# A change to a kernel

A Trainium2 kernel in Tile. Each change is traced through the code before it is run; then its result is given, and at the end why.

## The inputs

From the reference program:

~~~python
D_MODEL = 1024
BATCH = 1
SEQ = 256
DEPTH = 1
N_META = 16
BLOCK = 128
PAD_FRONT = BLOCK - N_META
HEAD_DIM = 64
FOX_HEADS = 8
SWA_Q_HEADS = 8
SWA_KV_HEADS = 2
WINDOW = 128
N_BUCKETS = 32
MAX_DISTANCE = 128
D_FF = 2816
EPS = 1e-6
NEG = -1e30
FORGET_BIAS_INIT = 2.0
FOX_W = FOX_HEADS * HEAD_DIM
SWA_QW = SWA_Q_HEADS * HEAD_DIM
SWA_KVW = SWA_KV_HEADS * HEAD_DIM
D_IN = 3 * FOX_W + FOX_HEADS + SWA_QW + 2 * SWA_KVW + 2 * D_MODEL
DEPTH_2 = 2
N_MIXERS = 2
N_A = (DEPTH_2 + 1) // 2
N_B = DEPTH_2 // 2
CHUNK = 128
A_WIDTH = D_MODEL
A_GROUPS = 8
A_GROUP_DIM = A_WIDTH // A_GROUPS
N_HEADS = 8
HEAD_DIM_2 = D_MODEL // N_HEADS // 2
V_HEAD_DIM = 2 * HEAD_DIM_2
QK_WIDTH = N_HEADS * 2 * HEAD_DIM_2
V_WIDTH = N_HEADS * V_HEAD_DIM
Q_BLOCK = 128
ROT_DIM = HEAD_DIM_2 // 4
ROPE_THETA = 500000.0
D_FF_2 = 4 * D_MODEL
PLE_DIM = 256
MAX_POS_OFFSET = 4096
RMS_EPS = 1e-6
LN_EPS = 1e-5
SUBLN_EPS = 1e-5
_drawn_inputs = setup_inputs
def setup_inputs(seed=0):
    out = dict(first_inputs(seed))
    for name, value in second_inputs(seed + 1).items():
        if name != "x":
            out[name + "_2"] = value
    return out
def setup_inputs(seed=0):
    import zlib
    import numpy as np
    out = dict(_drawn_inputs(seed))
    spreads = {}
    factors = {'forget_bias': 28.88,
     'fox_q_norm': 3.124,
     'fox_k_norm': 3.106,
     'swa_q_norm': 5.824,
     'swa_k_norm': 6.53,
     'swa_sinks': 8.0,
     'g_ple_pre_2': 4.957,
     'a_ln_g_2': 3.549,
     'a_ln_b_2': 7.77,
     'b_lam_q1_2': 8.0,
     'b_lam_k1_2': 4.471,
     'b_lam_q2_2': 8.0,
     'b_subln_g_2': 2.701,
     'ple_b_gate_2': 25.636}
    for name, (base, spread) in spreads.items():
        noise = np.random.default_rng([zlib.crc32(name.encode()), seed]).standard_normal(out[name].shape)
        drawn = base * np.exp(spread * noise) if base else spread * noise
        out[name] = __import__('jax').numpy.asarray(drawn.astype(out[name].dtype))
    for name, factor in factors.items():
        out[name] = (out[name] * factor).astype(out[name].dtype)
    return out
~~~

## The kernel

This version passes the check below. Parts that the changes do not touch are left out, as marked.

~~~python
import math
from collections import deque
from contextlib import ExitStack
import numpy as np
import concourse.bass as bass
import concourse.tile as tile
from concourse import mybir
from concourse._compat import with_exitstack
F32 = mybir.dt.float32
F32R = mybir.dt.float32r
I32 = mybir.dt.int32
ACT = mybir.ActivationFunctionType
ALU = mybir.AluOpType
PSUM = bass.MemoryType.PSUM
D = 1024
KD = 8
T = 272
M0 = 16
S = 256
FF = 22
FF2 = 32
NEG = -1e30
EPS = 1e-6
LAMBDA_INIT = 0.8 - 0.6 * math.exp(-0.3 * 1)
OH0 = 271
OH1 = 383
OHL = OH0 + OH1
TOK3 = [(0, 128), (128, 128), (256, 16)]
TOK2 = [(0, 128), (128, 128)]
PC = {}
# ... lines 31 to 47 left out
CC = {"ident": 0, "ones": 128, "bones": 256, "mask": 258, "tril": 530, "invf": 658, "sgn": 659, "end": 660}
# ... lines 49 to 66 left out
    def bucket(d):
        n = max(d, 0)
        if n < 16:
            return n
        v = np.log(np.float32(n) / np.float32(16)) / np.float32(math.log(8.0)) * np.float32(16)
        return min(16 + int(v), 31)
# ... lines 73 to 80 left out
def kernel_body(ctx, tc, hT_in, w_in_all, par_in, cst_in, oh_in, tab_in, pT_in, pos_in,
                           ln_in, wsT_in, out, plan, upto=99):
    nc = tc.nc
    PEe, V, A, G = nc.tensor, nc.vector, nc.scalar, nc.gpsimd
    perm = ctx.enter_context(tc.tile_pool(name="perm", bufs=1))
    wst_p = ctx.enter_context(tc.tile_pool(name="wst", bufs=1))
    whl_p = ctx.enter_context(tc.tile_pool(name="whl", bufs=1))
    big = ctx.enter_context(tc.tile_pool(name="big", bufs=1))
    tmp = ctx.enter_context(tc.tile_pool(name="tmp", bufs=2))
    ps_p = ctx.enter_context(tc.tile_pool(name="ps", bufs=1, space=PSUM))
    drm = ctx.enter_context(tc.tile_pool(name="drm", bufs=1, space=bass.MemoryType.DRAM))
    LOOK, NST = 3, 4
# ... lines 93 to 95 left out
    def parts(n):
        return [slice(i * 1024 // n, (i + 1) * 1024 // n) for i in range(n)]
    def load(u, n=1):
        if u >= n_units:
            return
        t = wst_p.tile([128, 1024], F32, name="ws", tag="ws", bufs=NST)
        for c in parts(n):
            nc.sync.dma_start(out=t[:, c], in_=w_in_all[u * 128:(u + 1) * 128, c])
        stage[u] = t
    def prep_hi(u, n=1):
        if u < n_units:
            h = whl_p.tile([128, 1024], F32R, name="wh", tag="wh", bufs=LOOK + 3)
            for c in parts(n):
                A.activation(out=h[:, c], in_=stage[u][:, c], func=ACT.Copy)
            whi[u] = h
    def prep_lo(u, n=1):
        if u < n_units:
            l = whl_p.tile([128, 1024], F32R, name="wl", tag="wl", bufs=LOOK + 2)
            s = stage.pop(u)
            for c in parts(n):
                V.tensor_tensor(out=l[:, c], in0=s[:, c], in1=whi[u][:, c].bitcast(F32), op=ALU.subtract)
            wlo[u] = l
            load(u + NST)
    def ahead():
        prep_hi(st["u"] + 1)
        prep_lo(st["u"])
        st["u"] += 1
    def need(u):
        while st["u"] <= u + LOOK:
            ahead()
    side = []
    def start(gen):
        s = [0, gen, False]
        side.append(s)
        return s
    def step(s):
        try:
            s[0] = next(s[1])
            if s[0] is None:
                s[0] = 1
        except StopIteration:
            s[2] = True
            side.remove(s)
    def pump():
        for s in list(side):
            s[0] -= 1
            if s[0] <= 0 and not s[2]:
                step(s)
    def drain(s=None):
        if s is None:
            while side:
                for x in list(side):
                    if not x[2]:
                        step(x)
        else:
            while not s[2]:
                step(s)
    def block(name, k, m, n=1):
        pump()
        b = st["b"]
        st["b"] += n
        for i in range(n):
            plan.append((name, k, m + i))
        u, o = divmod(b, 8)
        need(u)
        return whi[u][:, o * 128:(o + n) * 128], wlo[u][:, o * 128:(o + n) * 128]
    def mm3(ps, wh, wl, xh, xl, first, last):
        PEe.matmul(ps, lhsT=wh, rhs=xh, start=first, stop=False)
        PEe.matmul(ps, lhsT=wh, rhs=xl, start=False, stop=False)
        PEe.matmul(ps, lhsT=wl, rhs=xh, start=False, stop=last)
    def mmps():
        return ps_p.tile([128, 512], F32, name="mm", tag="mm", bufs=4)
    def aux(tag):
        return ps_p.tile([128, 512], F32, name="x" + tag, tag="x" + tag, bufs=2 if tag == "o" else 1)
    def gemm(name, groups, K, rhs, ncol, evac):
        for g in groups:
            ps = [mmps() if i < 4 else aux("o") for i in range(len(g))]
            for k in range(K):
                xh, xl = rhs(k)
                for i, m in enumerate(g):
                    wh, wl = block(name, k, m)
                    mm3(ps[i][:, 0:ncol], wh, wl, xh, xl, k == 0, k == K - 1)
            stages = [evac(m, ps[i][:, 0:ncol]) or [] for i, m in enumerate(g)]
            for j in range(max(len(x) for x in stages)):
                for x in stages:
                    if j < len(x):
                        x[j]()
    def slot(i, shape, dt, name):
        return big.tile(shape, dt, name=name, tag=f"slot{i}")
    def tt(shape, name, dt=F32, bufs=2):
        return tmp.tile(shape, dt, name=name, tag=name, bufs=bufs)
    def ta(shape, name):
        return tmp.tile(shape, F32, name=name, tag="ring", bufs=6)
    cst = perm.tile([128, CC["end"]], F32, name="cst")
    par = perm.tile([128, PC["end"]], F32, name="par")
    hT = perm.tile([128, KD, T], F32, name="hT")
    xt = {}
    def C(name, n, p=128):
        return cst[0:p, CC[name]:CC[name] + n]
    def P(name, j=0, n=1, p=128):
        return par[0:p, PC[name] + j:PC[name] + j + n]
# ... lines 197 to 205 left out
    for u in range(3, NST):
        load(u)
    ident = C("ident", 128)
    ones = C("ones", 128)
    nhalf = perm.tile([128, 32], F32, name="nhalf")
    G.memset(nhalf, -0.5)
    def split_x(src, gcol, hi, lo):
        A.activation(out=hi, in_=src, func=ACT.Copy, scale=gcol)
        V.scalar_tensor_tensor(out=lo, in0=src, scalar=gcol, in1=hi.bitcast(F32), op0=ALU.mult, op1=ALU.subtract)
    def split(src, hi, lo):
        A.activation(out=hi, in_=src, func=ACT.Copy)
        V.tensor_tensor(out=lo, in0=src, in1=hi.bitcast(F32), op=ALU.subtract)
    class Sq:
        def __init__(self, ncol):
            self.n, self.ncol, self.s = 0, ncol, []
        def square(self, src):
            s = tt([128, self.ncol], "acc" if self.n == 0 else "sq", bufs=2 if self.n == 0 else 4)
            A.activation(out=s, in_=src, func=ACT.Square)
            if self.n == 0:
                self.acc = s
            self.s.append(s)
            self.last = s
            self.n += 1
        def accum(self, i):
            if 0 < i < 7:
                V.tensor_tensor(out=self.acc, in0=self.acc, in1=self.s[i], op=ALU.add)
        def add(self, src):
            self.square(src)
            self.accum(self.n - 1)
    res = {}
    def norm_gen(sq, ncol, eps, waits, copy=True):
        toks = TOK3 if ncol == T else TOK2
        if waits[0]:
            yield waits[0]
        sa, sb = aux("t"), aux("s")
        st = [sa[:, 0:1], sb[:, 0:1], sb[:, 1:2]]
        def stat(b, src, first, last):
            c0, n = toks[b]
            PEe.matmul(st[b][0:n], lhsT=src[:, c0:c0 + n], rhs=ones[:, 0:1], start=first, stop=last)
        stat(0, sq.acc, True, False)
        stat(1, sq.acc, True, False)
        if waits[1]:
            yield waits[1]
        r = tt([128, 4], "r")
        stat(0, sq.last, False, True)
        stat(1, sq.last, False, True)
        if ncol == T:
            stat(2, sq.acc, True, False)
            stat(2, sq.last, False, True)
        for b, (c0, n) in enumerate(toks):
            V.tensor_scalar(out=r[0:n, b:b + 1], in0=st[b][0:n], scalar1=1.0 / D, scalar2=eps, op0=ALU.mult, op1=ALU.add)
        G.tensor_tensor(out=r[:, 0:2], in0=r[:, 0:2], in1=nhalf[:, 0:2], op=ALU.pow)
        if ncol == T:
            G.tensor_tensor(out=r[0:16, 2:3], in0=r[0:16, 2:3], in1=nhalf[0:16, 0:1], op=ALU.pow)
        res["r"] = r
        if waits[2]:
            yield waits[2]
        rp = aux("t")
        for b, (c0, n) in enumerate(toks):
            PEe.matmul(rp[:, c0:c0 + n], lhsT=r[0:n, b:b + 1].to_broadcast([n, 128]), rhs=ident[0:n, 0:n], start=True, stop=True)
        res["Rp"] = rp
        if copy:
            R = tt([128, T], "R")
            A.activation(out=R[:, 0:ncol], in_=rp[:, 0:ncol], func=ACT.Copy)
            res["R"] = R
    def new_x():
        xt["h"] = big.tile([128, KD, T], F32R, name="xh", tag="xh")
        xt["l"] = big.tile([128, KD, T], F32R, name="xl", tag="xl")
    def xr(c0, ncol):
        h, l = xt["h"], xt["l"]
        return lambda k: (h[:, k, c0:c0 + ncol], l[:, k, c0:c0 + ncol])
    def resid(c0, gnext, sq):
        def f(m, ps):
            h = hT[:, m, c0:]
            V.scalar_tensor_tensor(out=h, in0=ps, scalar=0.5, in1=h, op0=ALU.mult, op1=ALU.add)
            split_x(h, P(gnext, m), xt["h"][:, m, c0:], xt["l"][:, m, c0:])
            sq.add(h)
        return f
    def finish(c0=M0):
        for k in range(KD):
            nc.sync.dma_start(out=out[k * 128:(k + 1) * 128, :], in_=hT[:, k, c0:c0 + S])
    sch = ctx.enter_context(tc.manual_schedule())
    new_x()
    sq = Sq(T)
    def first_x(k):
        split_x(hT[:, k], P("ffn1_norm", k), xt["h"][:, k], xt["l"][:, k])
    first_x(0)
    prep_hi(0, 2)
# ... lines 294 to 306 left out
    def swiglu(tag, ncol, sq, gnext, after):
        c0 = T - ncol
        rg = start(norm_gen(sq, ncol, EPS, (42, 1, 4)))
        per = 7 if ncol == T else 8
        ah = [slot(i, [128, per, ncol], F32R, "ah") for i in range((FF + per - 1) // per)]
        al = [slot(4 + i, [128, per, ncol], F32R, "al") for i in range((FF + per - 1) // per)]
        pend = {}
        def evac(m, ps):
            drain(rg)
            R = res["R"][:, 0:ncol]
            t = ta([128, T], "t")[:, 0:ncol]
            V.tensor_tensor(out=t, in0=ps, in1=R, op=ALU.mult)
            if m < FF:
                pend[m] = t
                return [lambda: A.activation(out=t, in_=t, func=ACT.Silu)]
            j = m - FF
            def product():
                V.tensor_tensor(out=t, in0=t, in1=pend.pop(j), op=ALU.mult)
            return [lambda: None, product, lambda: split(t, ah[j // per][:, j % per], al[j // per][:, j % per])]
        gemm(tag + "_w_in", [[0, FF, 1, FF + 1, 2, FF + 2]] + [[m] for j in range(3, FF) for m in (j, FF + j)],
             KD, xr(c0, ncol), ncol, evac)
        after()
        new_x()
        sq2 = Sq(ncol)
        gemm(tag + "_w_out", [[m] for m in range(KD)], FF,
             lambda k: (ah[k // per][:, k % per], al[k // per][:, k % per]), ncol, resid(c0, gnext, sq2))
        return sq2
    ebd = drm.tile([8, OHL], F32, name="ebd")
    ebr = drm.tile([128, 8 * OHL], F32, name="ebr")
    def bias_vectors():
        oh = big.tile([33, OHL], F32, name="oh", tag="f")
        tab = tmp.tile([33, 8], F32, name="tab", tag="tab", bufs=1)
        G.memset(tab[32:33, :], NEG)
        G.dma_start(out=oh, in_=oh_in)
        G.dma_start(out=tab[0:32, :], in_=tab_in)
        lq = tt([64, 2], "lq", bufs=1)
        V.tensor_tensor(out=lq, in0=P("lam_q", 0, 2, 64), in1=P("lam_k", 0, 2, 64), op=ALU.mult)
        yield 24
        e = big.tile([8, OHL], F32, name="eb", tag="ep")
        for c0, n in ((0, OH0), (OH0, OH1)):
            ps = aux("t")
            PEe.matmul(ps[0:8, 0:n], lhsT=tab, rhs=oh[:, c0:c0 + n], start=True, stop=True)
            A.activation(out=e[:, c0:c0 + n], in_=ps[0:8, 0:n], func=ACT.Copy)
            yield 3
        G.dma_start(out=ebd, in_=e)
        G.dma_start(out=ebr, in_=bass.AP(ebd.tensor, ebd.offset, [[0, 128], [1, 8 * OHL]]))
        ps = aux("t")
        PEe.matmul(ps[:, 0:2], lhsT=ones[0:64, :], rhs=lq, start=True, stop=True)
        yield 3
        le = tt([128, 2], "le", bufs=1)
        A.activation(out=le, in_=ps[:, 0:2], func=ACT.Exp)
        yield 8
        lam = perm.tile([128, 2], F32, name="lam")
        V.tensor_tensor(out=lam[:, 0:1], in0=le[:, 0:1], in1=le[:, 1:2], op=ALU.subtract)
        V.tensor_scalar(out=lam[:, 0:1], in0=lam[:, 0:1], scalar1=LAMBDA_INIT, scalar2=None, op0=ALU.add)
        V.tensor_scalar(out=lam[:, 1:2], in0=P("subln_g"), scalar1=1.0 - LAMBDA_INIT, scalar2=None, op0=ALU.mult)
        rot["lam"], rot["g"] = lam[:, 0:1], lam[:, 1:2]
    rot = {}
    sq = swiglu("ffn1", T, sq, "mix_norm", lambda: start(bias_vectors()))
    if upto == 1:
        return finish()
    idr = perm.tile([16, 16], F32R, name="idr")
    V.tensor_copy(out=idr, in_=ident[0:16, 0:16])
    sel = perm.tile([16, 1024], F32R, name="sel")
    V.tensor_copy(out=sel.rearrange("p (c j) -> p c j", j=64), in_=ident[0:16, 0:16].unsqueeze(2).to_broadcast([16, 16, 64]))
    gq = perm.tile([128, 2], F32, name="gq")
    V.tensor_scalar(out=gq[:, 0:1], in0=P("fox_q_norm"), scalar1=0.125, scalar2=None, op0=ALU.mult)
    V.tensor_scalar(out=gq[:, 1:2], in0=P("swa_q_norm"), scalar1=0.125, scalar2=None, op0=ALU.mult)
    nsink = perm.tile([128, 8], F32, name="nsink")
    V.tensor_scalar(out=nsink, in0=P("swa_sinks", 0, 8), scalar1=-1.0, scalar2=None, op0=ALU.mult)
    wfa = perm.tile([128, 2, 64], F32R, name="wfa")
    split(P("w_fa", 0, 64), wfa[:, 0], wfa[:, 1])
    def mixer(sq, gnext):
        rg = start(norm_gen(sq, T, EPS, (24, 2, 5)))
        x = xr(0, T)
        xs = xr(M0, S)
        s0 = big.tile([128, 1744], F32, name="s0", tag="slot0")
# ... lines 384 to 389 left out
        of = slot(5, [128, 2, 4, S], F32R, "of")
        osw = slot(6, [128, 2, 4, S], F32R, "osw")
        sb = [slot(7, [128, 4, 416], F32, "sb"), big.tile([128, 4, 416], F32, name="sbf", tag="f")]
        qbn = big.tile([128, 4, T], F32, name="qbn", tag="ep")
        hnk = big.tile([16, 4, T], F32R, name="hnk", tag="pT")
        nck = hnk[0:8, 2:4]
        def evac_R(ps, out):
            V.tensor_tensor(out=out, in0=ps, in1=res["R"][:, T - ps.shape[1]:], op=ALU.mult)
        class HeadNorm:
            def __init__(self):
                self.dst, self.g, self.sp = [], [], None
            def add(self, ps, dst, gcol):
                drain(rg)
                evac_R(ps, dst)
                s = ta([128, T], "hsq")
                A.activation(out=s, in_=dst, func=ACT.Square)
                self.dst.append(dst)
                self.g.append(gcol)
                return start(self.stat(len(self.dst) - 1, s))
            def stat(self, i, s):
                yield 3 + 2 * (i % 4)
                if self.sp is None:
                    self.sp = aux("s")
                for b, (c0, n) in enumerate(TOK3):
                    o = self.rows * b + 2 * i
                    PEe.matmul(self.sp[0:n, o:o + 2], lhsT=s[:, c0:c0 + n], rhs=C("bones", 2), start=True, stop=True)
# ... lines 416 to 477 left out
        def v_gen(raw, dst, c0):
            yield 3
            pv = aux("t")
            for b, (t0, n) in enumerate(TOK3):
                PEe.transpose(pv[0:n, 128 * b:128 * b + 128], raw[:, t0:t0 + n], ident)
            A.activation(out=dst[:, 0:2, c0:c0 + 128], in_=pv[:, 0:256].rearrange("p (b c) -> p b c", b=2), func=ACT.Copy)
            A.activation(out=dst[0:16, 2, c0:c0 + 128], in_=pv[0:16, 256:384], func=ACT.Copy)
        def evac_v(dst):
            def f(m, ps):
                raw = big.tile([128, T], F32, name="raw", tag="sin" if m % 2 else "cos")
                evac_R(ps, raw)
                start(v_gen(raw, dst, 128 * m))
            return f
# ... lines 491 to 536 left out
        def at_b(i):
            p, mx = hs[i]
            V.reciprocal(out=mx[:, 4:6], in_=mx[:, 2:4])
            for b, (o0, l) in enumerate(((0, 144), (145, 272))):
                V.tensor_scalar(out=p[:, o0:o0 + l], in0=p[:, o0:o0 + l], scalar1=mx[:, 4 + b:5 + b], scalar2=None,
                                op0=ALU.mult)
            hs[i] = p
        def at_c(i):
# ... lines 545 to 555 left out
            t = big.tile([128, 384], F32, name="pt", tag="pt" if i % 2 else "praw")
# ... lines 557 to 560 left out
        def at_e(i):
            h, r, q, k, v, bias, o, t, j = heads[i]
            pt, pc, po = hs.pop(i)
            o0, o1 = po[r, 0:128], po[r, 128:256]
            PEe.matmul(o0, lhsT=v[:, 0], rhs=pt[:, 0:128], start=True, stop=False)
            PEe.matmul(o0, lhsT=v[0:16, 1], rhs=pc[:, 0:128], start=False, stop=True)
            PEe.matmul(o1, lhsT=v[:, 0], rhs=pt[:, 128:256], start=True, stop=False)
            PEe.matmul(o1, lhsT=v[:, 1], rhs=pt[:, 256:384], start=False, stop=False)
            PEe.matmul(o1, lhsT=v[0:16, 2], rhs=pc[:, 128:256], start=False, stop=True)
            if j:
                split(po[:, 0:256], o[:, 0, t], o[:, 1, t])
        def attn_gen():
            at_a(0)
# ... lines 574 to 586 left out
        def evac_gate(g):
            def f(m, ps):
                t = tt([128, T], "t")[:, 0:S]
                evac_R(ps, t)
                A.activation(out=gate[g][:, m], in_=t, func=ACT.Tanh, scale=0.5)
            return f
        gemm("wga", [[m] for m in range(KD)], KD, xs, S, evac_gate(0))
        gemm("wgb", [[m] for m in range(KD)], KD, xs, S, evac_gate(1))
        yh = slot(0, [128, KD, S], F32R, "yh")
        yl = slot(1, [128, KD, S], F32R, "yl")
        yf = slot(2, [128, KD, S], F32, "yf")
        def evac_f(m, ps):
            V.scalar_tensor_tensor(out=yf[:, m], in0=gate[0][:, m], scalar=1.0, in1=ps, op0=ALU.add, op1=ALU.mult)
        def evac_s(m, ps):
            t = tt([128, T], "t")[:, 0:S]
            V.scalar_tensor_tensor(out=t, in0=gate[1][:, m], scalar=1.0, in1=ps, op0=ALU.add, op1=ALU.mult)
            V.tensor_tensor(out=t, in0=t, in1=yf[:, m], op=ALU.add)
            split(t, yh[:, m], yl[:, m])
        singles = [[m] for m in range(KD)]
        gemm("wbf", singles, 4, lambda k: (of[:, 0, k], of[:, 1, k]), S, evac_f)
        drain()
        gemm("wbs", singles, 4, lambda k: (osw[:, 0, k], osw[:, 1, k]), S, evac_s)
        new_x()
        sq2 = Sq(S)
        gemm("w_out", [[0, 1, 2, 3], [4], [5], [6], [7]], KD, lambda k: (yh[:, k], yl[:, k]), S, resid(M0, gnext, sq2))
        return sq2
    sq = mixer(sq, "ffn2_norm")
# ... lines 614 to 616 left out
    def late_loads():
        w = big.tile([128, 2, KD, 128], F32, name="wsb", tag="slot3")
        g = slot(7, [128, 2, D], F32, "lnb")
        G.dma_start(out=w[:, 0], in_=wsT_in.rearrange("p (g t) -> p g t", g=KD))
        G.dma_start(out=w[:, 1], in_=bass.AP(ln_in.tensor, ln_in.offset + 2 * D, [[0, 128], [128, KD], [1, 128]]))
        G.dma_start(out=g, in_=bass.AP(ln_in.tensor, ln_in.offset, [[0, 128], [D, 2], [1, D]]))
        V.tensor_tensor(out=w[:, 0], in0=w[:, 0], in1=C("tril", 128).unsqueeze(1).to_broadcast([128, KD, 128]), op=ALU.mult)
        pi = big.tile([128, S], I32, name="posi", tag="sin")
        G.dma_start(out=pi, in_=bass.AP(pos_in.tensor, pos_in.offset, [[0, 128], [1, S]]))
        late["pos"] = pi
        late["ws"], late["bs"], late["ln"] = w[:, 0], w[:, 1], g
    sq = swiglu("ffn2", S, sq, ("g_mix_pre", 0), late_loads)
    if upto == 3:
        return finish()
    FIRST4 = [[0, 1, 2, 3]] + [[m] for m in range(4, KD)]
    FIRST6 = [[0, 1, 2, 3, 4, 5]] + [[m] for m in range(6, KD)]
    hs_ = hT[:, :, M0:]
    class Post:
        def __init__(self, gpost):
            self.g = gpost
            self.f = big.tile([128, KD, S], F32, name="f", tag="f")
            self.sq = Sq(S)
        def evac(self, m, ps):
            self.sq.add(ps)
            A.activation(out=self.f[:, m], in_=ps, func=ACT.Copy, scale=P(self.g, m))
        def finish(self, gnext, filler=None):
            rg = start(norm_gen(self.sq, S, EPS, (1, 2, 3) if filler else (0, 0, 0), False))
            if filler:
                filler()
            drain(rg)
            R = res["Rp"][:, 0:S]
            if not gnext:
                for m in range(0, KD, 2):
                    t = slot(m // 2, [128, 2, S], F32, "t2")
                    h = hs_[:, m:m + 2]
                    V.tensor_tensor(out=t, in0=self.f[:, m:m + 2], in1=R.unsqueeze(1).to_broadcast([128, 2, S]), op=ALU.mult)
                    V.tensor_tensor(out=h, in0=h, in1=t, op=ALU.add)
                    nc.sync.dma_start(out=out[m * 128:(m + 2) * 128, :].rearrange("(a p) t -> p a t", p=128), in_=h)
                return None
            new_x()
            sq2 = Sq(S)
            for m in range(KD + 1):
                if m < KD:
                    t = tt([128, T], "t")[:, 0:S]
                    h = hs_[:, m]
                    V.tensor_tensor(out=t, in0=self.f[:, m], in1=R, op=ALU.mult)
                    V.tensor_tensor(out=h, in0=h, in1=t, op=ALU.add)
                    A.activation(out=xt["h"][:, m, M0:], in_=h, func=ACT.Copy, scale=P(gnext, m))
                    sq2.square(h)
                if m:
                    i = m - 1
                    V.scalar_tensor_tensor(out=xt["l"][:, i, M0:], in0=hs_[:, i], scalar=P(gnext, i),
                                           in1=xt["h"][:, i, M0:].bitcast(F32), op0=ALU.mult, op1=ALU.subtract)
                    sq2.accum(i)
                    if m in (3, 5, 7):
                        ahead()
            return sq2
    def proj_tokens(name, m0, evac, rg):
        h, l = xt["h"], xt["l"]
        ps = {(f, b): mmps() for f in range(2) for b in range(2)}
        for k in range(KD):
            for f in range(2):
                wh, wl = block(name, k, m0 + 4 * f, 4)
                for b in range(2):
                    c = slice(M0 + 128 * b, M0 + 128 * b + 128)
                    xh, xl, o = h[:, k, c], l[:, k, c], ps[f, b]
                    PEe.matmul(o, lhsT=xh, rhs=wh, start=k == 0, stop=False)
                    PEe.matmul(o, lhsT=xh, rhs=wl, start=False, stop=False)
                    PEe.matmul(o, lhsT=xl, rhs=wh, start=False, stop=k == KD - 1)
        drain(rg)
        for b in range(2):
            for f in range(2):
                evac(b, f, ps[f, b])
    pl = {}
    def ple_load(i):
        raw = big.tile([128, 2, S], F32, name="praw", tag="praw")
        G.dma_start(out=raw, in_=pT_in[:, i * 2 * S:(i + 1) * 2 * S].rearrange("p (k t) -> p k t", k=2))
        pl["p"] = big.tile([128, 2, 2, S], F32R, name="pT", tag="pT")
        split(raw, pl["p"][:, 0], pl["p"][:, 1])
        pl["e"] = big.tile([128, KD, S], F32, name="ep", tag="ep")
    def ple_proj(i, ms):
        def evac(m, ps):
            A.activation(out=pl["e"][:, m], in_=ps, func=ACT.Copy)
        gemm(("proj", i), [[m] for m in ms], 2, lambda k: (pl["p"][:, 0, k], pl["p"][:, 1, k]), S, evac)
    def ple(i, sq, gnext):
        rg = start(norm_gen(sq, S, EPS, (29, 1, 4)))
        po = Post(("g_ple_post", i))
        def evac(m, ps):
            drain(rg)
            t = ta([128, T], "t")[:, 0:S]
            V.tensor_tensor(out=t, in0=ps, in1=res["R"][:, 0:S], op=ALU.mult)
            def product():
                V.tensor_tensor(out=t, in0=t, in1=pl["e"][:, m], op=ALU.mult)
                po.sq.square(t)
            def keep():
                A.activation(out=po.f[:, m], in_=t, func=ACT.Copy, scale=P(("g_ple_post", i), m))
                po.sq.accum(m)
            return [lambda: A.activation(out=t, in_=t, func=ACT.Sigmoid, bias=P(("ple_b_gate", i), m)), product, keep]
        gemm(("pgate", i), FIRST4, KD, xr(M0, S), S, evac)
        return po.finish(gnext)
    def sqrelu(i, sq, after):
        rg = start(norm_gen(sq, S, EPS, (43, 1, 4)))
        ah = [slot(j, [128, 8, S], F32R, "rh") for j in range(4)]
        al = [slot(4 + j, [128, 8, S], F32R, "rl") for j in range(4)]
        def evac(m, ps):
            drain(rg)
            t = ta([128, T], "t")[:, 0:S]
            V.scalar_tensor_tensor(out=t, in0=ps, scalar=0.0, in1=res["R"][:, 0:S], op0=ALU.max, op1=ALU.mult)
            return [lambda: A.activation(out=t, in_=t, func=ACT.Square),
                    lambda: split(t, ah[m // 8][:, m % 8], al[m // 8][:, m % 8])]
        gemm(("up", i), [[0, 1, 2, 3, 4, 5]] + [[m] for m in range(6, FF2)], KD, xr(M0, S), S, evac)
        after()
        po = Post(("g_ffn_post", i))
        gemm(("down", i), [[m] for m in range(KD)], FF2, lambda k: (ah[k // 8][:, k % 8], al[k // 8][:, k % 8]), S, po.evac)
        return po.finish(("g_ple_pre", i), lambda: ple_proj(i, range(4, 8)))
    def gmlp(sq):
        rg = start(norm_gen(sq, S, EPS, (15, 1, 1)))
        v = slot(1, [128, 2, D], F32, "gv")
        u = slot(0, [128, KD, S], F32, "gu")
        yh = slot(2, [128, KD, S], F32R, "gyh")
        yl = slot(4, [128, KD, S], F32R, "gyl")
        ws, bs, ln = late["ws"], late["bs"], late["ln"]
        def evac_v(b, f, ps):
            A.activation(out=v[:, b, 512 * f:512 * f + 512], in_=ps, func=ACT.Gelu_apprx_tanh, scale=res["r"][:, b:b + 1])
        proj_tokens("a_w_in", 8, evac_v, rg)
        def layernorm():
            yield 2
            for b in range(2):
                st6 = tt([128, 2, 6], "bst")
                for f in range(2):
                    V.bn_stats(out=st6[:, f], in_=v[:, b, 512 * f:512 * f + 512])
                mv = tt([128, 4], "mv")
                V.bn_aggr(out=mv[:, 0:2], in_=st6)
                V.tensor_scalar(out=mv[:, 2:3], in0=mv[:, 1:2], scalar1=1e-5, scalar2=None, op0=ALU.add)
                G.tensor_tensor(out=mv[:, 2:3], in0=mv[:, 2:3], in1=nhalf[:, 0:1], op=ALU.pow)
                yield 3
                V.tensor_scalar(out=v[:, b], in0=v[:, b], scalar1=mv[:, 0:1], scalar2=mv[:, 2:3], op0=ALU.subtract, op1=ALU.mult)
                yield 3
                V.tensor_tensor(out=v[:, b], in0=v[:, b], in1=ln[:, 0], op=ALU.mult)
                yield 3
                V.tensor_tensor(out=v[:, b], in0=v[:, b], in1=ln[:, 1], op=ALU.add)
                yield 3
        lg = start(layernorm())
        def spatial(g):
            ps = aux("o")
            for b in range(2):
                PEe.matmul(ps[:, 128 * b:128 * b + 128], lhsT=v[:, b, 128 * g:128 * g + 128], rhs=ws[:, g], start=True, stop=True)
            t = ta([128, T], "s")[:, 0:S]
            V.tensor_tensor(out=t.rearrange("p (b c) -> p b c", b=2), in0=ps[:, 0:S].rearrange("p (b c) -> p b c", b=2),
                            in1=bs[:, g].unsqueeze(1).to_broadcast([128, 2, 128]), op=ALU.add)
            V.tensor_tensor(out=t, in0=t, in1=u[:, g], op=ALU.mult)
            split(t, yh[:, g], yl[:, g])
        def evac_u(m, ps):
            t = tt([128, T], "t")[:, 0:S]
            V.tensor_tensor(out=t, in0=ps, in1=res["R"][:, 0:S], op=ALU.mult)
            A.activation(out=u[:, m], in_=t, func=ACT.Gelu_apprx_tanh)
            if m >= 5:
                drain(lg)
                spatial(m - 5)
        gemm("a_w_in", [[m] for m in range(KD)], KD, xr(M0, S), S, evac_u)
        for g in range(3, KD):
            spatial(g)
        po = Post(("g_mix_post", 0))
        gemm("a_w_out", FIRST4, KD, lambda k: (yh[:, k], yl[:, k]), S, po.evac)
        ple_load(0)
        return po.finish(("g_ffn_pre", 0), lambda: ple_proj(0, range(4)))
    sq = gmlp(sq)
    if upto == 4:
        return finish()
    def rotary_tables():
        pi = late["pos"]
        a, n, t = ta([128, S], "ra"), ta([128, S], "rn"), ta([128, S], "rt")
        yield 6
        V.tensor_copy(out=a, in_=pi)
        cos = big.tile([128, S], F32, name="cos", tag="cos")
        sin = big.tile([128, S], F32, name="sin", tag="sin")
        V.tensor_scalar(out=a, in0=a, scalar1=C("invf", 1), scalar2=None, op0=ALU.mult)
        V.tensor_scalar(out=n, in0=a, scalar1=1.0 / (2 * math.pi), scalar2=12582912.0, op0=ALU.mult, op1=ALU.add)
        V.tensor_scalar(out=n, in0=n, scalar1=12582912.0, scalar2=None, op0=ALU.subtract)
        yield 6
        c1 = 6.28125
        c2 = float(np.float32(round((2 * math.pi - c1) * 2 ** 20) / 2 ** 20))
        c3 = 2 * math.pi - c1 - c2
        for cc in (c1, c2, c3):
            V.scalar_tensor_tensor(out=a, in0=n, scalar=-cc, in1=a, op0=ALU.mult, op1=ALU.add)
        V.tensor_scalar(out=a, in0=a, scalar1=3.1415925, scalar2=-3.1415925, op0=ALU.min, op1=ALU.max)
        yield 6
        A.activation(out=sin, in_=a, func=ACT.Sin)
        A.activation(out=t, in_=a, func=ACT.Sin, scale=0.5)
        yield 6
        V.tensor_tensor(out=t, in0=t, in1=t, op=ALU.mult)
        V.tensor_scalar(out=cos, in0=t, scalar1=-2.0, scalar2=1.0, op0=ALU.mult, op1=ALU.add)
        V.tensor_scalar(out=sin, in0=sin, scalar1=C("sgn", 1), scalar2=None, op0=ALU.mult)
        rot["c"], rot["s"] = cos, sin
    sq = sqrelu(0, sq, lambda: start(rotary_tables()))
    if upto == 5:
        return finish()
    sq = ple(0, sq, ("g_mix_pre", 1))
    if upto == 6:
        return finish()
    def diff(sq):
        rg = start(norm_gen(sq, S, EPS, (15, 1, 1)))
        v = slot(0, [128, 2, D], F32, "dv")
        oh_ = slot(1, [128, KD, S], F32R, "doh")
        ol_ = slot(2, [128, KD, S], F32R, "dol")
        def evac_v(b, f, ps):
            A.activation(out=v[:, b, 512 * f:512 * f + 512], in_=ps, func=ACT.Copy, scale=res["r"][:, b:b + 1])
        proj_tokens("qkv", 16, evac_v, rg)
        R = res["R"][:, 0:S]
        rc, rs = rot["c"], rot["s"]
        V.tensor_tensor(out=rc, in0=rc, in1=R, op=ALU.mult)
        V.tensor_tensor(out=rs, in0=rs, in1=R, op=ALU.mult)
        swap = list(range(8, 16)) + list(range(8)) + list(range(16, 32))
        def dt(i, shape, name):
            return big.tile(shape, F32, name=name, tag=f"slot{i}")
        work = [dt(3 + j, [128, 2048], "dw") for j in range(2)]
        qk = {}
        def evac_qk(m, ps):
            h, kind = m % 8, m // 8
            w = work[h % 2]
            d = w[:, 256 * kind:256 * kind + 256]
            t = tt([128, T], "t")[:, 0:S]
            V.stream_shuffle(out=t, in_=ps, mask=swap)
            V.tensor_tensor(out=d, in0=ps, in1=rc, op=ALU.mult)
            V.tensor_tensor(out=t, in0=t, in1=rs, op=ALU.mult)
            V.tensor_tensor(out=d, in0=d, in1=t, op=ALU.add)
            qk[h, kind] = d
        def head(h):
            w = work[h % 2]
            q, k = qk[h, 0], qk[h, 1]
            yield 5
            mx = tt([128, 16], "dmx")
            sc = [aux("s"), aux("t")]
            pr = []
            for c in range(2):
                r = slice(64 * c, 64 * c + 64)
                PEe.matmul(sc[c][:, 0:128], lhsT=q[r, 0:128], rhs=k[r, 0:128], start=True, stop=True)
                PEe.matmul(sc[c][:, 128:384], lhsT=q[r, 128:256], rhs=k[r, :], start=True, stop=True)
            for c in range(2):
                n = w[:, 512:896]
                p = w[:, 896 + 384 * c:1280 + 384 * c]
                for b, (c0, l, mk) in enumerate(((0, 128, C("mask", 272)[:, 144:272]), (128, 256, C("mask", 272)[:, 16:272]))):
                    i = 2 * b + c
                    V.tensor_tensor_reduce(out=n[:, c0:c0 + l], in0=sc[c][:, c0:c0 + l], in1=mk, scale=-0.125, scalar=3e38,
                                           op0=ALU.add, op1=ALU.min, accum_out=mx[:, i:i + 1])
                    A.activation(out=p[:, c0:c0 + l], in_=n[:, c0:c0 + l], func=ACT.Exp, scale=-1.0, bias=mx[:, i:i + 1],
                                 accum_out=mx[:, 4 + i:5 + i])
                pr.append(p)
            yield 6
            V.reciprocal(out=mx[:, 8:12], in_=mx[:, 4:8])
            V.tensor_scalar(out=mx[:, 8:12].rearrange("p (b c) -> p b c", c=2)[:, :, 1], in0=mx[:, 8:12].rearrange("p (b c) -> p b c", c=2)[:, :, 1],
                            scalar1=rot["lam"], scalar2=None, op0=ALU.mult)
            for b, (c0, l) in enumerate(((0, 128), (128, 256))):
                A.activation(out=pr[1][:, c0:c0 + l], in_=pr[1][:, c0:c0 + l], func=ACT.Copy, scale=mx[:, 9 + 2 * b:10 + 2 * b])
            for b, (c0, l) in enumerate(((0, 128), (128, 256))):
                V.scalar_tensor_tensor(out=pr[0][:, c0:c0 + l], in0=pr[0][:, c0:c0 + l], scalar=mx[:, 8 + 2 * b:9 + 2 * b],
                                       in1=pr[1][:, c0:c0 + l], op0=ALU.mult, op1=ALU.subtract)
            yield 5
            pt = aux("o")
            for j in range(3):
                PEe.transpose(pt[:, 128 * j:128 * j + 128], pr[0][:, 128 * j:128 * j + 128], ident)
            at = pr[1]
            A.activation(out=at, in_=pt[:, 0:384], func=ACT.Copy)
            yield 3
            po = aux("o")
            vh = lambda b: v[:, b, 128 * h:128 * h + 128]
            PEe.matmul(po[:, 0:128], lhsT=at[:, 0:128], rhs=vh(0), start=True, stop=True)
            PEe.matmul(po[:, 128:256], lhsT=at[:, 128:256], rhs=vh(0), start=True, stop=False)
            PEe.matmul(po[:, 128:256], lhsT=at[:, 256:384], rhs=vh(1), start=False, stop=True)
            o = ta([128, T], "s")[:, 0:S]
            for b in range(2):
                A.activation(out=o[:, 128 * b:128 * b + 128], in_=po[:, 128 * b:128 * b + 128], func=ACT.Square,
                             accum_out=mx[:, 12 + b:13 + b])
            V.tensor_scalar(out=mx[:, 12:14], in0=mx[:, 12:14], scalar1=1.0 / 128, scalar2=1e-5, op0=ALU.mult, op1=ALU.add)
            G.tensor_tensor(out=mx[:, 12:14], in0=mx[:, 12:14], in1=nhalf[:, 0:2], op=ALU.pow)
            for b in range(2):
                A.activation(out=o[:, 128 * b:128 * b + 128], in_=po[:, 128 * b:128 * b + 128], func=ACT.Copy,
                             scale=mx[:, 12 + b:13 + b])
            yield 6
            for b in range(2):
                PEe.transpose(po[:, 256 + 128 * b:384 + 128 * b], o[:, 128 * b:128 * b + 128], ident)
            split_x(po[:, 256:512], rot["g"], oh_[:, h], ol_[:, h])
        for h in range(KD):
            gemm("qkv", [[h], [8 + h]], KD, xr(M0, S), S, evac_qk)
            start(head(h))
        po = Post(("g_mix_post", 1))
        ple_load(1)
        gemm("w_o", FIRST4, KD, lambda k: (oh_[:, k], ol_[:, k]), S, po.evac)
        drain()
        return po.finish(("g_ffn_pre", 1), lambda: ple_proj(1, range(4)))
    sq = diff(sq)
    if upto == 7:
        return finish()
    sq = sqrelu(1, sq, lambda: None)
    if upto == 8:
        return finish()
    ple(1, sq, None)
def _pack(inputs, plan, n_units):
    w = {}
    f = lambda n: np.asarray(inputs[n])
    w["ffn1_w_in"], w["ffn1_w_out"] = f("ffn1_w_in")[0], f("ffn1_w_out")[0]
    w["ffn2_w_in"], w["ffn2_w_out"] = f("ffn2_w_in")[0], f("ffn2_w_out")[0]
# ... lines 919 to 926 left out
    w["w_out"] = f("w_out")[0]
    w["a_w_in"], w["a_w_out"] = f("a_w_in_2")[0], f("a_w_out_2")[0]
    w["qkv"], w["w_o"] = f("b_w_qkv_2")[0], f("b_w_o_2")[0]
    for i in range(2):
        w["up", i], w["down", i] = f("f_w_up_2")[i], f("f_w_down_2")[i]
        w["proj", i], w["pgate", i] = f("ple_w_proj_2")[i], f("ple_w_gate_2")[i]
    wall = np.zeros((n_units, 128, 8, 128), np.float32)
    for b, (name, k, m) in enumerate(plan):
# ... lines 935 to 937 left out
    def col(name, a):
        a = a.reshape(-1, 128).T
        par[:, PC[name]:PC[name] + a.shape[1]] = a
# ... lines 941 to 962 left out
_NAMES = ["hT", "wall", "par", "cst", "oh", "tab", "pT", "pos", "ln", "wsT"]
_UNITS = 386
def _build(shapes, upto=99):
    import concourse.bacc as _bacc
    nc = _bacc.Bacc("TRN2", target_bir_lowering=False, num_devices=1)
    args = [nc.dram_tensor(f"in_{n}_dram", s, mybir.dt.from_np(np.dtype(d)), kind="ExternalInput").ap()
            for n, (s, d) in zip(_NAMES, shapes)]
    args.append(nc.dram_tensor("out_0_dram", (D, S), F32, kind="ExternalOutput").ap())
    plan = []
    with tile.TileContext(nc) as tc:
        kernel_body(tc, *args, plan, upto)
    return nc, plan
def kernel(**inputs):
    from concourse.bass_utils import run_bass_kernel_spmd as _run
    arrs = _pack(inputs, [], _UNITS)
    nc, plan = _build([(a.shape, a.dtype) for a in arrs])
    arrs = _pack(inputs, plan, _UNITS)
    r = _run(nc, [{f"in_{n}_dram": a for n, a in zip(_NAMES, arrs)}], core_ids=[0])
    got = r.results[0]["out_0_dram"]
    return np.ascontiguousarray(got.T)[None]
~~~

## The check

Each version is built for the chip and then run in the instruction-level simulator with its race detector on. The run must end, and the outputs must be finite and agree with the reference within bounds. A version can fail by a data race, a semaphore race, a deadlock, NaN or inf, wrong values, a read of memory that it has not written, or a refusal by the build. The simulator fills memory that was never written with NaN and refuses most reads of bytes that still belong to an earlier tile. Tile gives a tile its slot at its first write; tiles of one tag take their slots in the order in which the code first writes them, while other ready work may be reordered; a deadlock over slots is found when the kernel is built.

## Change 1, to the kernel above

~~~diff
--- before.py
+++ after.py
@@ -167,19 +167,31 @@
         return ps_p.tile([128, 512], F32, name="mm", tag="mm", bufs=4)
     def aux(tag):
         return ps_p.tile([128, 512], F32, name="x" + tag, tag="x" + tag, bufs=2 if tag == "o" else 1)
-    def gemm(name, groups, K, rhs, ncol, evac):
+    def gemm(name, groups, K, rhs, ncol, evac, spare=0):
+        held = []
         for g in groups:
-            ps = [mmps() if i < 4 else aux("o") for i in range(len(g))]
+            ps = []
+            for i in range(len(g)):
+                if i >= 4 or (len(g) == 1 and spare):
+                    spare -= len(g) == 1
+                    ps.append(aux("o"))
+                else:
+                    ps.append(mmps())
             for k in range(K):
                 xh, xl = rhs(k)
                 for i, m in enumerate(g):
                     wh, wl = block(name, k, m)
                     mm3(ps[i][:, 0:ncol], wh, wl, xh, xl, k == 0, k == K - 1)
             stages = [evac(m, ps[i][:, 0:ncol]) or [] for i, m in enumerate(g)]
-            for j in range(max(len(x) for x in stages)):
+            for j in range(max(len(x) for x in stages) - 1):
                 for x in stages:
-                    if j < len(x):
+                    if j < len(x) - 1:
                         x[j]()
+            for f in held:
+                f()
+            held = [x[-1] for x in stages if x]
+        for f in held:
+            f()
     def slot(i, shape, dt, name):
         return big.tile(shape, dt, name=name, tag=f"slot{i}")
     def tt(shape, name, dt=F32, bufs=2):
@@ -212,9 +224,20 @@
     def split_x(src, gcol, hi, lo):
         A.activation(out=hi, in_=src, func=ACT.Copy, scale=gcol)
         V.scalar_tensor_tensor(out=lo, in0=src, scalar=gcol, in1=hi.bitcast(F32), op0=ALU.mult, op1=ALU.subtract)
+    def split_hi(src, hi):
+        A.activation(out=hi, in_=src, func=ACT.Copy)
+    def split_lo(src, hi, lo):
+        V.tensor_tensor(out=lo, in0=src, in1=hi.bitcast(F32), op=ALU.subtract)
     def split(src, hi, lo):
-        A.activation(out=hi, in_=src, func=ACT.Copy)
-        V.tensor_tensor(out=lo, in0=src, in1=hi.bitcast(F32), op=ALU.subtract)
+        split_hi(src, hi)
+        split_lo(src, hi, lo)
+    def split_xh(src, gcol, hi):
+        A.activation(out=hi, in_=src, func=ACT.Copy, scale=gcol)
+    def split_xl(src, gcol, hi, lo):
+        V.scalar_tensor_tensor(out=lo, in0=src, scalar=gcol, in1=hi.bitcast(F32), op0=ALU.mult, op1=ALU.subtract)
+    scrap = perm.tile([128, 1], F32, name="scrap")
+    def touch(func):
+        A.activation(out=scrap, in_=nhalf[:, 0:1], func=func)
     class Sq:
         def __init__(self, ncol):
             self.n, self.ncol, self.s = 0, ncol, []
@@ -277,9 +300,15 @@
     def resid(c0, gnext, sq):
         def f(m, ps):
             h = hT[:, m, c0:]
+            hi, lo, g = xt["h"][:, m, c0:], xt["l"][:, m, c0:], P(gnext, m)
             V.scalar_tensor_tensor(out=h, in0=ps, scalar=0.5, in1=h, op0=ALU.mult, op1=ALU.add)
-            split_x(h, P(gnext, m), xt["h"][:, m, c0:], xt["l"][:, m, c0:])
-            sq.add(h)
+            def act():
+                split_xh(h, g, hi)
+                sq.square(h)
+            def vec():
+                split_xl(h, g, hi, lo)
+                sq.accum(m)
+            return [act, vec]
         return f
     def finish(c0=M0):
         for k in range(KD):
@@ -318,13 +347,15 @@
             V.tensor_tensor(out=t, in0=ps, in1=R, op=ALU.mult)
             if m < FF:
                 pend[m] = t
-                return [lambda: A.activation(out=t, in_=t, func=ACT.Silu)]
+                return [lambda: A.activation(out=t, in_=t, func=ACT.Silu), lambda: None]
             j = m - FF
+            hi, lo = ah[j // per][:, j % per], al[j // per][:, j % per]
             def product():
                 V.tensor_tensor(out=t, in0=t, in1=pend.pop(j), op=ALU.mult)
-            return [lambda: None, product, lambda: split(t, ah[j // per][:, j % per], al[j // per][:, j % per])]
+            return [lambda: None, product, lambda: split_hi(t, hi), lambda: split_lo(t, hi, lo)]
+        touch(ACT.Silu)
         gemm(tag + "_w_in", [[0, FF, 1, FF + 1, 2, FF + 2]] + [[m] for j in range(3, FF) for m in (j, FF + j)],
-             KD, xr(c0, ncol), ncol, evac)
+             KD, xr(c0, ncol), ncol, evac, 2)
         after()
         new_x()
         sq2 = Sq(ncol)
@@ -598,10 +629,10 @@
         def evac_f(m, ps):
             V.scalar_tensor_tensor(out=yf[:, m], in0=gate[0][:, m], scalar=1.0, in1=ps, op0=ALU.add, op1=ALU.mult)
         def evac_s(m, ps):
-            t = tt([128, T], "t")[:, 0:S]
+            t = ta([128, T], "t")[:, 0:S]
             V.scalar_tensor_tensor(out=t, in0=gate[1][:, m], scalar=1.0, in1=ps, op0=ALU.add, op1=ALU.mult)
             V.tensor_tensor(out=t, in0=t, in1=yf[:, m], op=ALU.add)
-            split(t, yh[:, m], yl[:, m])
+            return [lambda: split_hi(t, yh[:, m]), lambda: split_lo(t, yh[:, m], yl[:, m])]
         singles = [[m] for m in range(KD)]
         gemm("wbf", singles, 4, lambda k: (of[:, 0, k], of[:, 1, k]), S, evac_f)
         drain()
@@ -712,7 +743,8 @@
                 A.activation(out=po.f[:, m], in_=t, func=ACT.Copy, scale=P(("g_ple_post", i), m))
                 po.sq.accum(m)
             return [lambda: A.activation(out=t, in_=t, func=ACT.Sigmoid, bias=P(("ple_b_gate", i), m)), product, keep]
-        gemm(("pgate", i), FIRST4, KD, xr(M0, S), S, evac)
+        touch(ACT.Sigmoid)
+        gemm(("pgate", i), FIRST4, KD, xr(M0, S), S, evac, 2)
         return po.finish(gnext)
     def sqrelu(i, sq, after):
         rg = start(norm_gen(sq, S, EPS, (43, 1, 4)))
@@ -722,15 +754,17 @@
             drain(rg)
             t = ta([128, T], "t")[:, 0:S]
             V.scalar_tensor_tensor(out=t, in0=ps, scalar=0.0, in1=res["R"][:, 0:S], op0=ALU.max, op1=ALU.mult)
-            return [lambda: A.activation(out=t, in_=t, func=ACT.Square),
-                    lambda: split(t, ah[m // 8][:, m % 8], al[m // 8][:, m % 8])]
-        gemm(("up", i), [[0, 1, 2, 3, 4, 5]] + [[m] for m in range(6, FF2)], KD, xr(M0, S), S, evac)
+            hi, lo = ah[m // 8][:, m % 8], al[m // 8][:, m % 8]
+            return [lambda: A.activation(out=t, in_=t, func=ACT.Square), lambda: split_hi(t, hi),
+                    lambda: split_lo(t, hi, lo)]
+        gemm(("up", i), [[0, 1, 2, 3, 4, 5]] + [[m] for m in range(6, FF2)], KD, xr(M0, S), S, evac, 2)
         after()
         po = Post(("g_ffn_post", i))
         gemm(("down", i), [[m] for m in range(KD)], FF2, lambda k: (ah[k // 8][:, k % 8], al[k // 8][:, k % 8]), S, po.evac)
         return po.finish(("g_ple_pre", i), lambda: ple_proj(i, range(4, 8)))
     def gmlp(sq):
-        rg = start(norm_gen(sq, S, EPS, (15, 1, 1)))
+        rg = start(norm_gen(sq, S, EPS, (6, 1, 2)))
+        touch(ACT.Gelu_apprx_tanh)
         v = slot(1, [128, 2, D], F32, "gv")
         u = slot(0, [128, KD, S], F32, "gu")
         yh = slot(2, [128, KD, S], F32R, "gyh")
@@ -757,25 +791,30 @@
                 V.tensor_tensor(out=v[:, b], in0=v[:, b], in1=ln[:, 1], op=ALU.add)
                 yield 3
         lg = start(layernorm())
-        def spatial(g):
-            ps = aux("o")
+        def spatial(g, ps):
             for b in range(2):
                 PEe.matmul(ps[:, 128 * b:128 * b + 128], lhsT=v[:, b, 128 * g:128 * g + 128], rhs=ws[:, g], start=True, stop=True)
             t = ta([128, T], "s")[:, 0:S]
-            V.tensor_tensor(out=t.rearrange("p (b c) -> p b c", b=2), in0=ps[:, 0:S].rearrange("p (b c) -> p b c", b=2),
-                            in1=bs[:, g].unsqueeze(1).to_broadcast([128, 2, 128]), op=ALU.add)
-            V.tensor_tensor(out=t, in0=t, in1=u[:, g], op=ALU.mult)
-            split(t, yh[:, g], yl[:, g])
+            def mix():
+                V.tensor_tensor(out=t.rearrange("p (b c) -> p b c", b=2), in0=ps[:, 0:S].rearrange("p (b c) -> p b c", b=2),
+                                in1=bs[:, g].unsqueeze(1).to_broadcast([128, 2, 128]), op=ALU.add)
+                V.tensor_tensor(out=t, in0=t, in1=u[:, g], op=ALU.mult)
+                split_hi(t, yh[:, g])
+            return [mix, lambda: split_lo(t, yh[:, g], yl[:, g])]
         def evac_u(m, ps):
             t = tt([128, T], "t")[:, 0:S]
             V.tensor_tensor(out=t, in0=ps, in1=res["R"][:, 0:S], op=ALU.mult)
             A.activation(out=u[:, m], in_=t, func=ACT.Gelu_apprx_tanh)
-            if m >= 5:
+            if m >= 4:
                 drain(lg)
-                spatial(m - 5)
-        gemm("a_w_in", [[m] for m in range(KD)], KD, xr(M0, S), S, evac_u)
-        for g in range(3, KD):
-            spatial(g)
+                return spatial(m - 4, aux("o"))
+        gemm("a_w_in", [[m] for m in range(KD)], KD, xr(M0, S), S, evac_u, 2)
+        rest = [spatial(g, aux(t)) for g, t in ((4, "o"), (5, "o"), (6, "s"), (7, "t"))]
+        for i in range(5):
+            if i < 4:
+                rest[i][0]()
+            if i:
+                rest[i - 1][1]()
         po = Post(("g_mix_post", 0))
         gemm("a_w_out", FIRST4, KD, lambda k: (yh[:, k], yl[:, k]), S, po.evac)
         ple_load(0)
@@ -815,7 +854,7 @@
     if upto == 6:
         return finish()
     def diff(sq):
-        rg = start(norm_gen(sq, S, EPS, (15, 1, 1)))
+        rg = start(norm_gen(sq, S, EPS, (13, 1, 2)))
         v = slot(0, [128, 2, D], F32, "dv")
         oh_ = slot(1, [128, KD, S], F32R, "doh")
         ol_ = slot(2, [128, KD, S], F32R, "dol")
@@ -831,16 +870,17 @@
             return big.tile(shape, F32, name=name, tag=f"slot{i}")
         work = [dt(3 + j, [128, 2048], "dw") for j in range(2)]
         qk = {}
-        def evac_qk(m, ps):
-            h, kind = m % 8, m // 8
-            w = work[h % 2]
-            d = w[:, 256 * kind:256 * kind + 256]
-            t = tt([128, T], "t")[:, 0:S]
+        def two(a):
+            return a.unsqueeze(1).to_broadcast([128, 2, S])
+        def evac_qk(h, ps):
+            ps = ps.rearrange("p (a b) -> p a b", a=2)
+            d = work[h % 2][:, 0:512].rearrange("p (a b) -> p a b", a=2)
+            t = slot(5 + h % 2, [128, 2, S], F32, "sw")
             V.stream_shuffle(out=t, in_=ps, mask=swap)
-            V.tensor_tensor(out=d, in0=ps, in1=rc, op=ALU.mult)
-            V.tensor_tensor(out=t, in0=t, in1=rs, op=ALU.mult)
+            V.tensor_tensor(out=t, in0=t, in1=two(rs), op=ALU.mult)
+            V.tensor_tensor(out=d, in0=ps, in1=two(rc), op=ALU.mult)
             V.tensor_tensor(out=d, in0=d, in1=t, op=ALU.add)
-            qk[h, kind] = d
+            qk[h, 0], qk[h, 1] = d[:, 0], d[:, 1]
         def head(h):
             w = work[h % 2]
             q, k = qk[h, 0], qk[h, 1]
@@ -896,8 +936,14 @@
             for b in range(2):
                 PEe.transpose(po[:, 256 + 128 * b:384 + 128 * b], o[:, 128 * b:128 * b + 128], ident)
             split_x(po[:, 256:512], rot["g"], oh_[:, h], ol_[:, h])
+        xq = xr(M0, S)
         for h in range(KD):
-            gemm("qkv", [[h], [8 + h]], KD, xr(M0, S), S, evac_qk)
+            ps = mmps()
+            for j in range(2):
+                for k in range(KD):
+                    wh, wl = block("qkv", k, h + 8 * j)
+                    mm3(ps[:, S * j:S * j + S], wh, wl, *xq(k), k == 0, k == KD - 1)
+            evac_qk(h, ps)
             start(head(h))
         po = Post(("g_mix_post", 1))
         ple_load(1)
~~~

### Trace

1. Hunks in order.
- `gemm`: new `spare` routes single groups to tag `xo` (2 bufs). The last stage of each group goes into `held` and runs after the next group's evacuation and stages.
- Splits: `split_hi`/`split_lo`/`split_xh`/`split_xl`. New `scrap` [128,1] in `perm`, and `touch`.
- `resid`: returns `[act, vec]`, tags `acc` and `sq`.
- `swiglu`: stage lists padded to 2 and 4; spare 2; touch.
- `evac_s`: `t` moves to tag `ring` (6 bufs) with two stages.
- `ple`: touch, spare 2.
- `sqrelu`: three stages (Square, hi, lo), spare 2.
- `gmlp`: norm waits, `spatial(g, ps)` in stages, last four in `xo`, `xo`, `xs`, `xt`.
- `diff`: waits, one `mm` bank for q and k, `evac_qk` on [128,2,256], `t` in slot5/slot6.

2. Does the `gemm` loop run each stage once? With lists of length n, trips 0..n-2 run and `x[-1]` is held, then flushed by the next group or the final loop. Empty lists give `range(-1)`, which runs nothing, and `if x` guards `x[-1]`. `Post.evac` and `evac_gate` return None, so they are unchanged. The mixer evacuations in the omitted lines cannot be judged.

3. Does `spare` go wrong? For `swiglu` the first group takes four `mm` and two `xo`; `spare -= False` leaves 2. Groups [3] and [25] take `xo` and bring it to 0, then `mmps()`. The earlier `xo` tiles were read by `evac` before the third is written. `norm_gen` uses only `xt` and `xs`. This closes.

4. `scrap` adds 4 bytes per partition before padding, and `touch` reads `nhalf[:, 0:1]`, written by `G.memset(nhalf, -0.5)`. ScalarE reads and writes SBUF legally. Growth is small; closed.

5. `resid` in `w_out` of the mixer, groups [0,1,2,3],[4]...: `act` for 0..3 writes `acc`, s1, s2, s3. Group [4] writes s4 into the fourth `sq` slot, and then the held `vec`s run `accum(0..3)`. Group [5] writes s5 into the slot of s1, whose accum has been issued. At m=7, `sq.last` is s7 and `accum(7)` does nothing. `split_xl` reads `hi`, written in `act`. The final flush precedes the next `norm_gen`, so the statistics are complete.

6. `ring` in `swiglu`, 6 slots. First group tiles: m=0,22,1,23,2,24. Products pop m=0,1,2 before any hold, so only three tiles (22, 23, 24) have pending `split_lo`. Group [3] needs a seventh tile: tile m=0 has had its last reader issued. Its trailing held loop then issues the three `split_lo`s. Group [25] takes tile m=1's slot, already read. In steady state one tile is held. This closes with the three silu tiles as the margin.

7. `ring` in `sqrelu`: the first group is `[0, 1, 2, 3, 4, 5]`, and every evac does `t = ta([128, T], "t")`, so six tiles fill `bufs=6`. Trip 0 squares all six and trip 1 runs `split_hi` on all six. The third entry, `lambda: split_lo(t, hi, lo)`, is held for all six, and each reads `in0=src`, that is, `t`. Are any of the six slots free before the next allocation? Group [6] runs its 8 k trips (24 matmuls), then `evac(6)` writes a seventh ring tile with `V.scalar_tensor_tensor(out=t, in0=ps, scalar=0.0, ...)`. `for f in held: f()` comes after that evacuation and after the Square and `split_hi` of group 6. So the write needs a slot whose owner still has a VectorE reader placed later in the same stream.

8. Can anything else free a slot? The closures are the only remaining readers, and no earlier code calls them. No other ring user intervenes. The six `split_lo`s do not depend on tile 6, so a scheduler free to hoist them would escape. But the kernel enters `ctx.enter_context(tc.manual_schedule())` before all this, and its hand-placed order (`pump`, `ahead`, staged evacuations) points to written order being kept. With that order VectorE holds: write t6 (waits for release of t0), ..., `split_lo` t0. The Trainium skill states that the VectorE queue is strict FIFO, so the later reader cannot overtake. That is a cycle over slots.

9. `ple`: FIRST4 holds four tiles; the fifth takes a free slot, then `keep` 0..3 run. `square` uses acc, s1..s3, then s4, within four buffers. No cycle. `evac_s` holds one tile at a time; closed.

10. `gmlp`: m=4 drains `lg`, so `v` is normalised before `spatial(0, aux("o"))`. `mix` reads `u[:, g]` with g=m-4, written four groups earlier. For the last four, `u[:, 4..7]` exist; `xo` tiles of m=6 and m=7 were read by their `mix`, and `xs`/`xt` were last read by the norm's evacuation. Each `ta` is first written in `mix`; at i=1 `mix` 5 precedes `split_lo` 4, two live tiles. No trouble.

11. `diff`: the q group closes with `stop` at k=7, then the k half starts with `start` in the same bank. The skill's PSUM page says `first_mm` clears bits over the bank, not data, so q stays. Block order is still h then 8+h, so `plan` is kept. `t` is [128,2,256], 2048 bytes, in slot5 or slot6, whose earlier `rl` tiles were last read by "down". VectorE takes one PSUM input per instruction (`ps` with `two(rc)`), which is legal. `work[h%2]` is rewritten 32 blocks after head h-2 started, and its q and k reads come at pump 5.

12. The changed PSUM, `sq`, shape and spare accesses close. What stays open is the seventh `ring` tile in the "up" gemm: six tiles held by `split_lo`s issued only after it. It is certain if the manual schedule keeps written order and avoided only by reordering. The forecast is a slot deadlock, reported at build.

Verdict before the run: it deadlocks (chance of passing: 17 in 100).

### Result

The version deadlocked.

~~~text
DeadlockException: Deadlock detected!
Tile t_8471 (needed by I-8472, InstTensorScalarPtr from kernel.py::756) is waiting for a slot of tag 'ring' of pool 'tmp' (bufs=6); all of that tag's slots are held by t_8416, t_8418, t_8420, t_8422, t_8424, t_8426.
Tile ws_8486 (needed by I-8487, InstDMACopy from kernel.py::103) is waiting for a slot of tag 'ws' (without tag= or offset=, a tile's tag is its name) of pool 'wst' (bufs=4); all of that tag's slots are held by ws_8315, ws_8345, ws_8375, ws_8445.
If the tiles on a line above must be live at the same time, raise bufs= for their tag or give some of them another tag.
  line 1024, in kernel: nc, plan = _build([(a.shape, a.dtype) for a in arrs])
  line 1018, in _build: with tile.TileContext(nc) as tc:
~~~

## Trying a fix

Steps 7 and 8 found it. `t_8471`, needed by `I-8472`, is the seventh `ring` tile, and the six listed holders fill `bufs=6`. Their held `split_lo` readers are issued too late. The wait of `ws_8486` is likely a consequence. The repair must issue six held readers before the next evacuation.

~~~diff
--- before.py
+++ after.py
@@ -183,4 +183,8 @@
                     wh, wl = block(name, k, m)
                     mm3(ps[i][:, 0:ncol], wh, wl, xh, xl, k == 0, k == K - 1)
+            if len(held) > 4:
+                for f in held:
+                    f()
+                held = []
             stages = [evac(m, ps[i][:, 0:ncol]) or [] for i, m in enumerate(g)]
             for j in range(max(len(x) for x in stages) - 1):
~~~

The six `split_lo` calls now precede the seventh `ring` write, for both `sqrelu` calls; no generator takes a `ring` tile in between. Each held stage still runs once, and no memory is added. `swiglu` also flushes its six entries there, while groups of four or one keep their order. A second fault that the deadlock hid, such as the three-dimensional `stream_shuffle` in `diff` or the space for `scrap`, remains the main risk. Chance of passing: 82 in 100.

The patched version passed the check.

The pass confirms that flushing the six entries before the next evacuation cures the fault; the patched version was not run on a chip. It gives up the deferral past that evacuation for the first groups of `swiglu` and `sqrelu`, where `swiglu` did not need it. "The repair must issue six held readers" is too strong: by the slot count, one `split_lo` before the seventh write would do. No other printed gemm holds six.

## Why change 1 failed

Under a kept order, a tile's first write cannot get a slot whose owner's last reader comes later on the same engine; the check's text gives the slot rule. Before the change the gemm ran each stage, `split` included, before the next group, so no ring tile of the first "up" group still had a reader to come. The first `swiglu` group was safe even with the change, because three of its six tiles have their last reader in `product`.

On a chip. The build stops while the instructions are being ordered, so no program exists and nothing reaches a chip.

The trace in hindsight. Steps 7 and 8 decided it, and both hold on the seventh tile. One count in step 11 is off by one: `start` sets the counter to 0, so the first pump only reaches `yield 5`, and the q and k reads come at pump 6, still far inside the 32 blocks. Step 8's claim that written order is kept under `tc.manual_schedule()` was inferred from the code's shape; the deadlock supports it for this write. Its strict FIFO point was not needed, since the cycle arises while ordering. Step 2 left the mixer's omitted evacuations open. The patched version settles that they, the shared q/k bank and the `spatial` banks meet the simulator's check. It leaves groups of four and of one as the change wrote them, so it also runs the cases of steps 5 and 9 with four last stages held past the next evacuation. It does not test step 6's count, since the first `swiglu` group is now flushed before the seventh tile.

To carry over. When a change defers a group's last stage past the next group's evacuation under a manual schedule, count for each group the tiles of the tag that still have a reader to come, and add those that the next group writes before the deferred readers are issued. If that exceeds the tag's `bufs`, a new tile's first write waits on readers placed after it.
